# Synchronisation of the layer-1 pooling matmuls with the transposed activation tiles

A Trainium2 kernel in raw Bass, reviewed for correctness before it was run.

## The reference

~~~python
import jax
import jax.numpy as jnp
from jax import lax
import numpy as np
D_MODEL = 1024
BATCH = 1
SEQ = 256
DEPTH = 4
DEC_BATCH = 8
DEC_SEQ = 8
PAST_LEN = 2048
PAGE_SIZE = 128
N_MIXERS = 4
EPS = 1e-6
CHUNK = 128
D_A = D_MODEL
A_GROUPS = 8
A_GDIM = D_A // A_GROUPS
POOL_WINDOWS = (2, 4, 8, 16)
POOL_GROUPS = len(POOL_WINDOWS)
POOL_GDIM = D_MODEL // POOL_GROUPS
POOL_BUF = max(POOL_WINDOWS) - 1
D_C = D_MODEL
CONV_WIDTH = 31
CONV_BUF = CONV_WIDTH - 1
GDN_HEADS = 8
GDN_DK = 128
GDN_DV = 128
GDN_CONV = 4
GDN_BUF = GDN_CONV - 1
GDN_QKV = GDN_HEADS * (2 * GDN_DK + GDN_DV)
GDN_CHUNK = 64
D_FF = 2816
FFN_CONV = 3
FFN_BUF = FFN_CONV - 1
N_A = (DEPTH + 3) // 4
N_B = (DEPTH + 2) // 4
N_C = (DEPTH + 1) // 4
N_D = DEPTH // 4
kernel_name = 'hybrid_chunkmlp_pool_conformer_gdn_step'
F32 = jnp.float32
def rmsnorm(x, g):
    xf = x.astype(F32)
    y = xf * lax.rsqrt(jnp.mean(xf * xf, axis=-1, keepdims=True) + EPS)
    return y.astype(x.dtype) * g
def layernorm(x, g, b):
    xf = x.astype(F32)
    mu = jnp.mean(xf, axis=-1, keepdims=True)
    var = jnp.mean(jnp.square(xf - mu), axis=-1, keepdims=True)
    return ((xf - mu) * lax.rsqrt(var + EPS)).astype(x.dtype) * g + b
def l2norm(x):
    xf = x.astype(F32)
    return (xf * lax.rsqrt(jnp.sum(xf * xf, axis=-1, keepdims=True) + EPS)).astype(x.dtype)
def causal_dwconv(x, buf, w):
    k, c = w.shape
    t = x.shape[1]
    xp = jnp.concatenate([buf.astype(x.dtype), x], axis=1)
    y = lax.conv_general_dilated(xp, w[:, None, :].astype(x.dtype), window_strides=(1,),
                                 padding='VALID', dimension_numbers=('NWC', 'WIO', 'NWC'),
                                 feature_group_count=c)
    return y, xp[:, t:]
def chunk_mlp(h, start_pos, w_in, b_in, ln_g, ln_b, w_s, b_s, w_out):
    bsz, t, _ = h.shape
    u, v = jnp.split(jax.nn.gelu(h @ w_in + b_in), 2, axis=-1)
    v = layernorm(v, ln_g, ln_b)
    n_chunks = -(-t // CHUNK)
    vp = jnp.pad(v, ((0, 0), (0, n_chunks * CHUNK - t), (0, 0)))
    vp = vp.reshape(bsz, n_chunks, CHUNK, A_GROUPS, A_GDIM)
    causal = jnp.tril(jnp.ones((CHUNK, CHUNK), dtype=bool))
    ws = jnp.where(causal, w_s, 0.0)
    mixed = jnp.einsum('gij,bnjgc->bnigc', ws, vp) + b_s.T[None, None, :, :, None]
    mixed = mixed.reshape(bsz, n_chunks * CHUNK, D_A)[:, :t]
    last_start = ((start_pos + t - 1) // CHUNK) * CHUNK - start_pos
    return (u * mixed) @ w_out, v[:, last_start:]
def multiscale_pool(h, buf, start_pos, w_grp, scale):
    bsz, t, _ = h.shape
    hp = jnp.concatenate([buf.astype(h.dtype), h], axis=1)
    cs = jnp.pad(jnp.cumsum(hp.astype(F32), axis=1), ((0, 0), (1, 0), (0, 0)))
    pos = start_pos + jnp.arange(t)
    outs = []
    for gi, win in enumerate(POOL_WINDOWS):
        sl = slice(gi * POOL_GDIM, (gi + 1) * POOL_GDIM)
        hi = cs[:, POOL_BUF + 1:POOL_BUF + 1 + t, sl]
        lo = cs[:, POOL_BUF + 1 - win:POOL_BUF + 1 - win + t, sl]
        cnt = jnp.minimum(pos + 1, win).astype(F32)[None, :, None]
        outs.append((hi - lo) / cnt)
    pooled = jnp.concatenate(outs, axis=-1).astype(h.dtype) - h
    pooled = pooled.reshape(bsz, t, POOL_GROUPS, POOL_GDIM)
    y = jnp.einsum('btgc,gcd->btgd', pooled, w_grp).reshape(bsz, t, D_MODEL) * scale
    return y, hp[:, t:]
def conformer_conv(h, buf, w_pw1, b_pw1, w_dw, b_dw, ln_g, ln_b, w_pw2, b_pw2):
    a, gt = jnp.split(h @ w_pw1 + b_pw1, 2, axis=-1)
    z = a * jax.nn.sigmoid(gt)
    z, new_buf = causal_dwconv(z, buf, w_dw)
    z = jax.nn.silu(layernorm(z + b_dw, ln_g, ln_b))
    return z @ w_pw2 + b_pw2, new_buf
def chunk_gated_delta(q, k, v, g, beta, s0):
    bsz, t, nh, _ = q.shape
    dv = v.shape[-1]
    c = GDN_CHUNK if t >= GDN_CHUNK else t
    n = -(-t // c)
    pad = n * c - t
    def blocks(a):
        a = jnp.pad(a.astype(F32), ((0, 0), (0, pad)) + ((0, 0),) * (a.ndim - 2))
        a = a.reshape((bsz, n, c) + a.shape[2:])
        return jnp.moveaxis(a, (1, 3), (0, 2))
    qb, kb, vb, gb, bb = blocks(q), blocks(k), blocks(v), blocks(g), blocks(beta)
    gc = jnp.cumsum(gb, axis=-1)
    incl = jnp.tril(jnp.ones((c, c), dtype=bool))
    strict = jnp.tril(jnp.ones((c, c), dtype=bool), k=-1)
    decay = jnp.exp(jnp.where(incl, gc[..., :, None] - gc[..., None, :], -jnp.inf))
    k_beta = kb * bb[..., None]
    lmat = jnp.where(strict, jnp.einsum('nbhid,nbhjd->nbhij', k_beta, kb) * decay, 0.0)
    rhs = jnp.concatenate([vb * bb[..., None], k_beta * jnp.exp(gc)[..., None]], axis=-1)
    sol = lax.linalg.triangular_solve(lmat + jnp.eye(c, dtype=F32), rhs, left_side=True,
                                      lower=True, unit_diagonal=True)
    u, w = sol[..., :dv], sol[..., dv:]
    qk = jnp.where(incl, jnp.einsum('nbhid,nbhjd->nbhij', qb, kb) * decay, 0.0)
    def step(s, xs):
        q_c, k_c, u_c, w_c, g_c, qk_c = xs
        v_new = u_c - jnp.einsum('bhck,bhkv->bhcv', w_c, s)
        o_c = (jnp.einsum('bhck,bhkv->bhcv', q_c * jnp.exp(g_c)[..., None], s)
               + jnp.einsum('bhij,bhjv->bhiv', qk_c, v_new))
        g_last = g_c[..., -1]
        s = (s * jnp.exp(g_last)[..., None, None]
             + jnp.einsum('bhck,bhcv->bhkv', k_c * jnp.exp(g_last[..., None] - g_c)[..., None], v_new))
        return s, o_c
    s_final, o = lax.scan(step, s0.astype(F32), (qb, kb, u, w, gc, qk))
    o = jnp.moveaxis(o, (0, 2), (1, 3)).reshape(bsz, n * c, nh, dv)[:, :t]
    return o.astype(q.dtype), s_final.astype(s0.dtype)
def gated_deltanet(h, conv_buf, s0, w_qkv, w_conv, w_ab, dt_bias, a_log, w_g, o_norm_g, w_out):
    bsz, t, _ = h.shape
    qkv, new_buf = causal_dwconv(h @ w_qkv, conv_buf, w_conv)
    qkv = jax.nn.silu(qkv)
    hk = GDN_HEADS * GDN_DK
    q = l2norm(qkv[..., :hk].reshape(bsz, t, GDN_HEADS, GDN_DK)) * (GDN_DK ** -0.5)
    k = l2norm(qkv[..., hk:2 * hk].reshape(bsz, t, GDN_HEADS, GDN_DK))
    v = qkv[..., 2 * hk:].reshape(bsz, t, GDN_HEADS, GDN_DV)
    ab = (h @ w_ab).astype(F32)
    beta = jax.nn.sigmoid(ab[..., :GDN_HEADS])
    g = -jnp.exp(a_log.astype(F32)) * jax.nn.softplus(ab[..., GDN_HEADS:] + dt_bias.astype(F32))
    o, s_new = chunk_gated_delta(q, k, v, g, beta, s0)
    gate = jax.nn.silu(h @ w_g).reshape(bsz, t, GDN_HEADS, GDN_DV)
    o = rmsnorm(o, o_norm_g) * gate
    return o.reshape(bsz, t, GDN_HEADS * GDN_DV) @ w_out, new_buf, s_new
def conv_ffn(h, buf, w_up, w_dw, b_dw, w_down):
    a, b = jnp.split(h @ w_up, 2, axis=-1)
    a, new_buf = causal_dwconv(a, buf, w_dw)
    return (jax.nn.silu(a + b_dw) * b) @ w_down, new_buf
def trunk(x, start_pos, pool_buf, conv_buf, gdnc_buf, gdns, ffn_buf, p):
    chunk_v, pool_new, conv_new, gdnc_new, gdns_new, ffn_new = [], [], [], [], [], []
    for i in range(DEPTH):
        j = i // N_MIXERS
        kind = i % N_MIXERS
        h = rmsnorm(x, p['norm_mix_g'][i])
        if kind == 0:
            y, vr = chunk_mlp(h, start_pos, p['a_w_in'][j], p['a_b_in'][j], p['a_ln_g'][j],
                              p['a_ln_b'][j], p['a_w_s'][j], p['a_b_s'][j], p['a_w_out'][j])
            chunk_v.append(vr)
        elif kind == 1:
            y, nb = multiscale_pool(h, pool_buf[j], start_pos, p['b_w_grp'][j], p['b_scale'][j])
            pool_new.append(nb)
        elif kind == 2:
            y, nb = conformer_conv(h, conv_buf[j], p['c_w_pw1'][j], p['c_b_pw1'][j], p['c_w_dw'][j],
                                   p['c_b_dw'][j], p['c_ln_g'][j], p['c_ln_b'][j],
                                   p['c_w_pw2'][j], p['c_b_pw2'][j])
            conv_new.append(nb)
        else:
            y, nb, ns = gated_deltanet(h, gdnc_buf[j], gdns[j], p['d_w_qkv'][j], p['d_w_conv'][j],
                                       p['d_w_ab'][j], p['d_dt_bias'][j], p['d_a_log'][j],
                                       p['d_w_g'][j], p['d_o_norm_g'][j], p['d_w_out'][j])
            gdnc_new.append(nb)
            gdns_new.append(ns)
        x = x + y
        h = rmsnorm(x, p['norm_ffn_g'][i])
        y, fb = conv_ffn(h, ffn_buf[i], p['f_w_up'][i], p['f_w_dw'][i], p['f_b_dw'][i], p['f_w_down'][i])
        ffn_new.append(fb)
        x = x + y
    x = rmsnorm(x, p['norm_final_g'])
    return (x, jnp.stack(chunk_v), jnp.stack(pool_new), jnp.stack(conv_new), jnp.stack(gdnc_new),
            jnp.stack(gdns_new), jnp.stack(ffn_new))
def setup_inputs(seed: int = 0) -> dict:
    key = jax.random.key(seed)
    ks = list(jax.random.split(key, 48))
    def nrm(shape, scale):
        return scale * jax.random.normal(ks.pop(), shape, F32)
    def gain(shape):
        return 1.0 + nrm(shape, 0.05)
    D = D_MODEL
    H = GDN_HEADS
    dt = jnp.exp(jax.random.uniform(ks.pop(), (N_D, H), F32, np.log(1e-3), np.log(1e-1)))
    a_init = jax.random.uniform(ks.pop(), (N_D, H), F32, 1.0, 16.0)
    return {
        'x_prompt': nrm((BATCH, SEQ, D), 1.0),
        'x_sample': nrm((DEC_BATCH, DEC_SEQ, D), 1.0),
        'state_pool': nrm((N_B, DEC_BATCH, POOL_BUF, D), 1.0),
        'state_conv': nrm((N_C, DEC_BATCH, CONV_BUF, D_C), 0.5),
        'state_gdn_conv': nrm((N_D, DEC_BATCH, GDN_BUF, GDN_QKV), 1.0),
        'state_gdn_S': nrm((N_D, DEC_BATCH, H, GDN_DK, GDN_DV), 0.3),
        'state_ffn_conv': nrm((DEPTH, DEC_BATCH, FFN_BUF, D_FF), 1.0),
        'norm_mix_g': gain((DEPTH, D)),
        'norm_ffn_g': gain((DEPTH, D)),
        'norm_final_g': gain((D,)),
        'a_w_in': nrm((N_A, D, 2 * D_A), D ** -0.5),
        'a_b_in': nrm((N_A, 2 * D_A), 0.02),
        'a_ln_g': gain((N_A, D_A)),
        'a_ln_b': nrm((N_A, D_A), 0.02),
        'a_w_s': nrm((N_A, A_GROUPS, CHUNK, CHUNK), CHUNK ** -0.5),
        'a_b_s': gain((N_A, A_GROUPS, CHUNK)),
        'a_w_out': nrm((N_A, D_A, D), 0.5 * D_A ** -0.5),
        'b_w_grp': nrm((N_B, POOL_GROUPS, POOL_GDIM, POOL_GDIM), POOL_GDIM ** -0.5),
        'b_scale': 0.3 + nrm((N_B, D), 0.05),
        'c_w_pw1': nrm((N_C, D, 2 * D_C), D ** -0.5),
        'c_b_pw1': nrm((N_C, 2 * D_C), 0.02),
        'c_w_dw': nrm((N_C, CONV_WIDTH, D_C), CONV_WIDTH ** -0.5),
        'c_b_dw': nrm((N_C, D_C), 0.02),
        'c_ln_g': gain((N_C, D_C)),
        'c_ln_b': nrm((N_C, D_C), 0.02),
        'c_w_pw2': nrm((N_C, D_C, D), 0.5 * D_C ** -0.5),
        'c_b_pw2': nrm((N_C, D), 0.02),
        'd_w_qkv': nrm((N_D, D, GDN_QKV), D ** -0.5),
        'd_w_conv': nrm((N_D, GDN_CONV, GDN_QKV), 0.5),
        'd_w_ab': nrm((N_D, D, 2 * H), 0.5 * D ** -0.5),
        'd_dt_bias': dt + jnp.log(-jnp.expm1(-dt)),
        'd_a_log': jnp.log(a_init),
        'd_w_g': nrm((N_D, D, H * GDN_DV), D ** -0.5),
        'd_o_norm_g': gain((N_D, GDN_DV)),
        'd_w_out': nrm((N_D, H * GDN_DV, D), 0.5 * (H * GDN_DV) ** -0.5),
        'f_w_up': nrm((DEPTH, D, 2 * D_FF), D ** -0.5),
        'f_w_dw': nrm((DEPTH, FFN_CONV, D_FF), FFN_CONV ** -0.5),
        'f_b_dw': nrm((DEPTH, D_FF), 0.02),
        'f_w_down': nrm((DEPTH, D_FF, D), 0.5 * D_FF ** -0.5),
    }
def reference(x_prompt, x_sample, state_pool, state_conv, state_gdn_conv, state_gdn_S, state_ffn_conv,
              norm_mix_g, norm_ffn_g, norm_final_g,
              a_w_in, a_b_in, a_ln_g, a_ln_b, a_w_s, a_b_s, a_w_out,
              b_w_grp, b_scale,
              c_w_pw1, c_b_pw1, c_w_dw, c_b_dw, c_ln_g, c_ln_b, c_w_pw2, c_b_pw2,
              d_w_qkv, d_w_conv, d_w_ab, d_dt_bias, d_a_log, d_w_g, d_o_norm_g, d_w_out,
              f_w_up, f_w_dw, f_b_dw, f_w_down):
    p = dict(norm_mix_g=norm_mix_g, norm_ffn_g=norm_ffn_g, norm_final_g=norm_final_g,
             a_w_in=a_w_in, a_b_in=a_b_in, a_ln_g=a_ln_g, a_ln_b=a_ln_b, a_w_s=a_w_s, a_b_s=a_b_s,
             a_w_out=a_w_out, b_w_grp=b_w_grp, b_scale=b_scale,
             c_w_pw1=c_w_pw1, c_b_pw1=c_b_pw1, c_w_dw=c_w_dw, c_b_dw=c_b_dw, c_ln_g=c_ln_g,
             c_ln_b=c_ln_b, c_w_pw2=c_w_pw2, c_b_pw2=c_b_pw2,
             d_w_qkv=d_w_qkv, d_w_conv=d_w_conv, d_w_ab=d_w_ab, d_dt_bias=d_dt_bias, d_a_log=d_a_log,
             d_w_g=d_w_g, d_o_norm_g=d_o_norm_g, d_w_out=d_w_out,
             f_w_up=f_w_up, f_w_dw=f_w_dw, f_b_dw=f_b_dw, f_w_down=f_w_down)
    bp = x_prompt.shape[0]
    dt = x_prompt.dtype
    (y_prompt, p_chunk_v, p_pool, p_conv, p_gdn_conv, p_gdn_S, p_ffn) = trunk(
        x_prompt, 0,
        jnp.zeros((N_B, bp, POOL_BUF, D_MODEL), dt),
        jnp.zeros((N_C, bp, CONV_BUF, D_C), dt),
        jnp.zeros((N_D, bp, GDN_BUF, GDN_QKV), dt),
        jnp.zeros((N_D, bp, GDN_HEADS, GDN_DK, GDN_DV), dt),
        jnp.zeros((DEPTH, bp, FFN_BUF, D_FF), dt), p)
    (y_sample, s_chunk_v, s_pool, s_conv, s_gdn_conv, s_gdn_S, s_ffn) = trunk(
        x_sample, PAST_LEN, state_pool, state_conv, state_gdn_conv, state_gdn_S, state_ffn_conv, p)
    return (y_prompt, y_sample, p_chunk_v, s_chunk_v, p_pool, s_pool, p_conv, s_conv,
            p_gdn_conv, s_gdn_conv, p_gdn_S, s_gdn_S, p_ffn, s_ffn)
_drawn_inputs = setup_inputs
def setup_inputs(seed=0):
    import zlib
    import numpy as np
    out = dict(_drawn_inputs(seed))
    spreads = {}
    factors = {'a_ln_b': 2.744, 'c_b_dw': 4.032, 'c_ln_b': 7.648, 'd_o_norm_g': 4.71, 'f_b_dw': 4.227}
    for name, (base, spread) in spreads.items():
        noise = np.random.default_rng([zlib.crc32(name.encode()), seed]).standard_normal(out[name].shape)
        drawn = base * np.exp(spread * noise) if base else spread * noise
        out[name] = jnp.asarray(drawn.astype(out[name].dtype))
    for name, factor in factors.items():
        out[name] = (out[name] * factor).astype(out[name].dtype)
    return out
~~~

## The kernel before

This version passed the check below.

Parts that the change does not touch are left out, as marked.

~~~python
from contextlib import ExitStack
import concourse.bass as bass
from concourse import mybir
F32 = mybir.dt.float32
F32R = mybir.dt.float32r
ACT = mybir.ActivationFunctionType
ALU = mybir.AluOpType
P = 128
D = 1024
KT = D // P
SEQ, NB, DEC = 256, 8, 8
NT = SEQ + NB * DEC
DEPTH = 4
DFF = 2816
FT = DFF // P
PARTS = ((0, 6), (6, 11), (11, 17), (17, 22))
EPS = 1e-6
SLOTS = 4
ARENA = 10984
CONVW = 31
PETAPS = (12, 12, 12, 12, 12, 12, 12, 14)
POOLW = (2, 4, 8, 16)
CHUNK = 64
CHUNKS = SEQ // CHUNK
TW = 3 * P
HEADS = 8
UNIT = KT * P
def padded(h):
    return h + SEQ + NB * (h + DEC)
FW, PW, CW, QW = padded(2), padded(15), padded(30), padded(3)
# ... lines 31 to 38 left out
COL, NCOL = _columns()
PHASES = []
# ... lines 41 to 51 left out
UNITS = _u
# ... lines 53 to 83 left out
def trunk_kernel(nc, t, out, layers=DEPTH):
    ctx = ExitStack()
    with ctx:
        def sb(name, shape, dt=F32):
            return ctx.enter_context(nc.sbuf_tensor(name, shape, dt))
        def sem(name):
            return ctx.enter_context(nc.semaphore(name))
        bank = [ctx.enter_context(nc.psum_tensor(f"bank{i}", [P, 512], F32)) for i in range(8)]
# ... lines 92 to 97 left out
        X = sb("X", [P, KT * NT])
# ... lines 99 to 107 left out
        R = sb("R", [P, NT])
# ... lines 109 to 122 left out
        M = sb("M", [P, ARENA])
# ... lines 124 to 142 left out
        band_steps, band_ready, band_scaled = sem("band_steps"), sem("band_ready"), sem("band_scaled")
        x_turned, xT_ready, p_turned, pT_ready = sem("x_turned"), sem("xT_ready"), sem("p_turned"), sem("pT_ready")
        colsum_done, colstd_ready = sem("colsum_done"), sem("colstd_ready")
        r_ready, pool_state = sem("r_ready"), sem("pool_state")
# ... lines 147 to 200 left out
        BW = 2 * P + 16 + 2 * NB * DEC
# ... lines 202 to 226 left out
        SS = two(NB * P)
# ... lines 228 to 231 left out
        WQ = two(2 * NT)
        VN = two(CHUNKS * P)
# ... lines 234 to 241 left out
        VX = bx
# ... lines 243 to 251 left out
        scr_g = nc.dram_tensor("scr_g", [HEADS, 2, NT], F32).ap()
        scr_n = nc.dram_tensor("scr_n", [2 * HEADS, NT], F32).ap()
        GDN_STORED = 18 + 1 + 2 * HEADS
        ZEROS = 9 + len(zeroed)
        BETA, GC, KDEC, EG = 0, 32, 64, 96
        C_BETA, C_GC, C_KDEC, C_EG, C_BEG = (HEADS * i for i in range(5))
# ... lines 258 to 263 left out
        G_READY, RW_READY, RN_READY, ROWS_READY = 3, 4, 5, 6
        GT_READY, RW_READY_A = 5, 7
        PAIR_STEPS = 46
        block = ctx.enter_context(nc.Block())
        NORMS = 2 * layers
        phases = [p for p in PHASES if p[1] < layers]
        LAST = START[phases[-1][0], phases[-1][1]] + phases[-1][2]
# ... lines 271 to 408 left out
        def _(pool):
# ... lines 410 to 449 left out
                    pool.tensor_tensor(QT[x], QT[x], mincl[:, 0:NT], ALU.mult).then_inc(qt_ready, 1)
                for k in range(4):
                    split_lo(b * 4 + (u0 + 4 + k), k, UNIT)
                for x in range(2):
                    h = b * 2 + x
                    pool.wait_ge(sv_done, h + 1)
                    last = sampled(eg[x][:, SEQ:NT])[:, :, DEC - 1:DEC].to_broadcast([P, NB, P])
                    pool.tensor_tensor(sampled(SS[x]), sampled(SS[x]), last, ALU.mult).then_inc(sdec_ready, 1)
                for x in range(2):
                    h = b * 2 + x
                    pool.wait_ge(vns_ready, h + 1)
                    pool.tensor_tensor(sampled(VX[x]), bcast(VNs[x], NB, P),
                                       mseq.rearrange("p (b t) -> p b t", t=1).to_broadcast([P, NB, P]),
                                       ALU.mult).then_inc(vx_ready, 1)
            def pooling_bands(g):
                w, B = POOLW[g], band[g]
                x, y = B[:, BAND0:BAND1], B[:, BAND1:BANDN]
                n, o = B[0:64, BANDN:BANDO], B[0:120, BANDO:BW]
                G.mark(pool.memset(B[:, 16:BW], 1.0 / w))
                G.mark(pool.tensor_copy(B[:, 0:16], par[:, COL["inv"] + 16 * g:COL["inv"] + 16 * g + 16]))
                G.wait()
                G.mark(pool.affine_select(out=x, in_=x, compare_op=ALU.is_ge, fill=0.0, base=0,
                                          pattern=[[1, P + 16]], channel_multiplier=-1))
                G.mark(pool.affine_select(out=y, in_=y, compare_op=ALU.is_ge, fill=0.0, base=0,
                                          pattern=[[1, P]], channel_multiplier=-1))
                n3, o3 = sampled(n), sampled(o)
                G.mark(pool.affine_select(out=n3, in_=n3, compare_op=ALU.is_ge, fill=0.0, base=0,
                                          pattern=[[DEC, NB], [1, DEC]], channel_multiplier=-1))
                G.mark(pool.affine_select(out=o3, in_=o3, compare_op=ALU.is_ge, fill=0.0, base=w - 16,
                                          pattern=[[-15, NB], [-1, DEC]], channel_multiplier=1))
                G.wait()
                G.mark(pool.affine_select(out=x, in_=x, compare_op=ALU.is_ge, fill=0.0, base=w - 1,
                                          pattern=[[-1, P + 16]], channel_multiplier=1))
                G.mark(pool.affine_select(out=y, in_=y, compare_op=ALU.is_ge, fill=0.0, base=w - 1,
                                          pattern=[[-1, P]], channel_multiplier=1))
                G.mark(pool.affine_select(out=n3, in_=n3, compare_op=ALU.is_ge, fill=0.0, base=0,
                                          pattern=[[-DEC, NB], [0, DEC]], channel_multiplier=1))
                pool.affine_select(out=o3, in_=o3, compare_op=ALU.is_ge, fill=0.0, base=14,
                                   pattern=[[15, NB], [0, DEC]], channel_multiplier=-1).then_inc(band_ready, 1)
                G.wait()
                G.mark(pool.affine_select(out=n3, in_=n3, compare_op=ALU.is_ge, fill=0.0, base=w - 1,
                                          pattern=[[-DEC, NB], [-1, DEC]], channel_multiplier=1))
                pool.tensor_tensor(x[:, 0:P], x[:, 0:P], ident[:, :], ALU.subtract).then_inc(band_ready, 1)
                pool.tensor_tensor(y, y, ident[:, :], ALU.subtract).then_inc(band_ready, 1)
                G.wait()
                pool.tensor_tensor(n, n, ident[0:64, 0:64], ALU.subtract).then_inc(band_ready, 1)
            def pool_states():
                pool.wait_ge(r_ready, 1)
                pool.wait_ge(pool_in, 16)
                pool.wait_ge(g_hi, KT * 3)
                x = Gf[:, :].rearrange("p (m t) -> p m t", t=NT)
                new = pnew.rearrange("p (m t) -> p m t", t=135)
                old = pst.rearrange("p (m b t) -> p m b t", b=NB, t=15)
                pool.tensor_tensor(new[:, :, 0:15], x[:, :, SEQ - 15:SEQ], R[:, SEQ - 15:SEQ]
                                   .rearrange("p (m t) -> p m t", m=1).to_broadcast([P, KT, 15]),
                                   ALU.mult).then_inc(pool_state, 1)
                for b in range(NB):
                    ins = pool.tensor_tensor(new[:, :, 22 + 15 * b:30 + 15 * b], x[:, :, SEQ + DEC * b:SEQ + DEC * (b + 1)],
                                             R[:, SEQ + DEC * b:SEQ + DEC * (b + 1)]
                                             .rearrange("p (m t) -> p m t", m=1).to_broadcast([P, KT, DEC]), ALU.mult)
                ins.then_inc(pool_state, 1)
                for b in range(NB):
                    ins = pool.tensor_copy(new[:, :, 15 + 15 * b:22 + 15 * b], old[:, :, b, 8:15])
                ins.then_inc(pool_state, 1)
            G = Steps(pool, band_steps)
            for name, l, n, w in phases:
                u0, first = START[name, l], 0
                if name == "a_in":
                    for k in range(4):
                        split_lo(k, k, w)
                    first = 1
                    pool.wait_ge(mix_in, 48)
                    for ap, width in ((wsT, 128), (wbd, 64)):
                        v = ap.rearrange("p (g i) -> p g i", i=width)
                        pool.affine_select(out=v, in_=v, compare_op=ALU.is_ge, fill=0.0, base=0,
                                           pattern=[[0, KT], [1, width]], channel_multiplier=-1)\
                            .then_inc(consts, 1)
                if name == "d_out":
                    first = 1
                if name == "d_vg":
                    for k in range(4):
                        split_lo(u0 + k, k, UNIT)
                    gdn_pair(0)
                    with pool.Fori(1, 4) as b:
                        gdn_pair(b)
                    continue
                if name == "c_pw1":
                    pool.wait_ge(par_in, 16)
                    for m in range(KT):
                        conv_weights(m)
                    continue
                if name == "f_up" and l == 0:
                    for b in range(n // 4):
                        for k in range(4):
                            split_lo(b * 4 + u0 + k, k, w)
                        if b in (2, 4, 6, 8):
                            pooling_bands(b // 2 - 1)
                    continue
                if name == "b_grp":
                    for k in range(4):
                        if k == 2:
                            pool_states()
                        split_lo(u0 + k, k, w)
                    first = 1
                with pool.Fori(first, n // 4) as b:
                    for k in range(4):
                        split_lo(b * 4 + (u0 + k), k, w or down_cols(k))
                if name == "d_ab":
                    pool.wait_ge(stored, 16 * 18)
                    pool.wait_ge(std_ready, 7)
                    for ap in zeroed:
                        pool.memset(ap, 0.0).then_inc(consts, 1)
                if name == "f_up" and l == 1 and l + 1 < layers:
                    pool.wait_ge(stored, 32)
                    if True:
                        pool.memset(zpad.rearrange("p (m c) -> p m c", c=CW)[:, :, 0:30], 0.0).then_inc(consts, 1)
        @block.tensor
        def _(pe):
            def unit(u, k, hh, hl, dst, tiles, start=True, stop=True, ready=None):
                pe.wait_ge(hi_ready, u + 1)
                pe.wait_ge(half_ready, u + 1)
                for n, kt in enumerate(tiles):
                    if n == len(tiles) // 2:
                        pe.wait_ge(lo_ready, u + 1)
                    if ready:
                        pe.wait_ge(ready[0], ready[1] + kt + 1)
                    h, lo = tile_of(hh, kt), tile_of(hl, kt)
                    wh, wl = whi[k][:, n * P:(n + 1) * P], wlo[k][:, n * P:(n + 1) * P]
                    nc.tensor.matmul(dst, wh, h, start=start and n == 0, stop=False)
                    nc.tensor.matmul(dst, wh, lo, start=False, stop=False)
                    ins = nc.tensor.matmul(dst, wl, h, start=False, stop=stop and n == len(tiles) - 1)
                ins.then_inc(unit_done, 1)
            def in_unit(u, k, ready=None):
                if not isinstance(u, int) or u > 2:
                    pe.wait_ge(evac, u - 2)
                unit(u, k, Gh, Gl, acc[k][:, 0:NT], range(KT), ready=ready)
            def norm_stat(e):
                pe.wait_ge(ssq_ready, KT * (e + 1))
                if e == 0:
                    pe.wait_ge(consts, 1)
                nc.tensor.matmul(stat[:, 0:NT], ones[:, :], ssq[:, :], start=True, stop=True).then_inc(stat_done, 1)
            def ln_stat_sum(n):
                pe.wait_ge(ln_sum, n)
                nc.tensor.matmul(stat[:, 0:NT], ones[:, :], ssq[:, :], start=True, stop=True).then_inc(ln_stat, 1)
            def first_body(name, l, e):
                u0 = START[name, l]
                in_unit(u0, 0, (g_ready, gains(e)))
                norm_stat(e)
                for k in range(1, 4):
                    in_unit(u0 + k, k)
            def more_bodies(name, l, first, end):
                u0 = START[name, l]
                with pe.Fori(first, end) as b:
                    for k in range(4):
                        in_unit(b * 4 + (u0 + k), k)
            def out_phase(name, l, tiles_of):
                u0, h0 = START[name, l], htile(l, False)
                for m in range(KT):
                    pe.wait_ge(evac, u0 + m - 2)
                    unit(u0 + m, m % 4, Hh, Hl, acc[m % 4][:, 0:NT], tiles_of(m), ready=(h_ready, h0))
            def down_phase(l):
                u0, h0 = START["f_down", l], htile(l, True)
                def out_tile(u, i, free, ready=None):
                    pe.wait_ge(evac, free)
                    for q, (a, z) in enumerate(PARTS):
                        unit(u + q, q, Hh, Hl, acc[i][:, 0:NT], range(a, z), q == 0, q == 3, ready)
                out_tile(u0, 0, u0 - 3, (h_ready, h0))
                out_tile(u0 + 4, 1, u0)
                if l == 0:
                    for m in range(2, KT):
                        out_tile(u0 + 4 * m, m % 2, u0 + 4 * (m - 1))
                        if m == KT - 2:
                            turn_pool_state()
                        turn_x(m - 2)
                    return
                with pe.Fori(1, 4) as b:
                    for i in range(2):
                        u = b * 8 + (u0 + 4 * i)
                        out_tile(u, i, u - 4)
            def turn_x(m):
                pe.wait_ge(g_hi, 2 * KT + m + 1)
                if m >= 2:
                    pe.wait_ge(xT_ready, m - 1)
                x, dst = tile_of(Gf, m), mixb[m % 2]
                nc.tensor.transpose(dst[:, 0:128], x[:, 0:128], ident[:, :])
                nc.tensor.transpose(dst[:, 128:256], x[:, 128:256], ident[:, :])
                nc.tensor.transpose(dst[0:64, 256:384], x[:, 256:320], ident[:, :]).then_inc(x_turned, 1)
            def turn_pool_state():
                pe.wait_ge(pool_in, 16)
                for m in range(KT):
                    ins = nc.tensor.transpose(acc[2 + m // 4][0:120, m % 4 * P:(m % 4 + 1) * P], tile_of(pst, m, 120), ident[:, :])
                ins.then_inc(p_turned, 1)
            def column_sums():
                pe.wait_ge(ssq_ready, KT * 3)
                nc.tensor.matmul(mixb[2][:, 0:1], ssq[:, 0:128], ones[:, 0:1], start=True, stop=True)
                nc.tensor.matmul(mixb[2][:, 1:2], ssq[:, 128:256], ones[:, 0:1], start=True, stop=True)
                nc.tensor.matmul(mixb[2][0:64, 2:3], ssq[:, 256:320], ones[:, 0:1], start=True, stop=True).then_inc(colsum_done, 1)
            def pool_tile(m):
                g, dst = m // 2, mixb[m % 2]
                B, C, px = bandr[g], band[g], pstT[:, m * P:(m + 1) * P]
                pe.wait_ge(xT_ready, KT)
                pe.wait_ge(pT_ready, 2)
                pe.wait_ge(band_scaled, 3 * (g + 1))
                if m >= 2:
                    pe.wait_ge(h_ready, htile(1, False) + m - 1)
                nc.tensor.matmul(dst[:, 128:256], xT[m][:, 128:256], B[:, BAND1:BANDN], start=True, stop=False)
                nc.tensor.matmul(dst[:, 128:144], xT[m][:, 0:128], B[:, 128:144], start=False, stop=True)
                nc.tensor.matmul(dst[:, 0:128], xT[m][:, 0:128], B[:, 0:128], start=True, stop=True)
                nc.tensor.matmul(dst[:, 256:320], px, C[0:120, BANDO:BW], start=True, stop=False)
                nc.tensor.matmul(dst[:, 256:320], xT[m][0:64, 256:384], B[0:64, BANDN:BANDO], start=False, stop=True)\
                    .then_inc(h_mid, 1)
            def ffn(l):
                first_body("f_up", l, 2 * l + 1)
                more_bodies("f_up", l, 1, 11)
                down_phase(l)
            first_body("a_in", 0, 0)
            for k in range(4):
                in_unit(4 + k, k)
            in_unit(8, 0)
            in_unit(9, 1)
            ln_stat_sum(1)
            for k in range(2, 6):
                in_unit(8 + k, k % 4)
            ln_stat_sum(2)
            for k in range(6, 8):
                in_unit(8 + k, k % 4)
            pe.wait_ge(consts, 8)
            def v_transposes(g):
                pe.wait_ge(v_ready, g + 1)
                if g >= 2:
                    pe.wait_ge(vtok_ready, g - 1)
                v, dst = tile_of(V3, g), mixb[g % 2]
                nc.tensor.transpose(dst[:, 0:128], v[:, 0:128], ident[:, :])
                nc.tensor.transpose(dst[:, 128:256], v[:, 128:256], ident[:, :])
                nc.tensor.transpose(dst[0:64, 256:384], v[:, 256:320], ident[:, :]).then_inc(vT_done, 1)
            def position_mix(g):
                pe.wait_ge(vtok_ready, g + 1)
                if g >= 1:
                    pe.wait_ge(mix_read, g)
                vt, w, dst = vtok[g % 2], wsT[:, g * 128:(g + 1) * 128], mixb[2]
                nc.tensor.matmul(dst[:, 0:128], vt[:, 0:128], w, start=True, stop=True)
                nc.tensor.matmul(dst[:, 128:256], vt[:, 128:256], w, start=True, stop=True)
                nc.tensor.matmul(dst[:, 256:320], vt[0:64, 256:384], wbd[:, g * 64:(g + 1) * 64],
                                 start=True, stop=True).then_inc(mixed, 1)
            v_transposes(0)
            for g in range(KT):
                if g + 1 < KT:
                    v_transposes(g + 1)
                position_mix(g)
            out_phase("a_out", 0, lambda m: range(KT))
            ffn(0)
            if layers > 1:
                turn_x(KT - 2)
                column_sums()
                turn_x(KT - 1)
                norm_stat(2)
                u0 = START["b_grp", 1]
                pool_tile(0)
                pool_tile(1)
                for m in range(KT):
                    if m + 2 < KT:
                        pool_tile(m + 2)
                    pe.wait_ge(evac, u0 + m - 2)
                    unit(u0 + m, m % 4, Hh, Hl, acc[m % 4][:, 0:NT], (m // 2 * 2, m // 2 * 2 + 1),
                         ready=(h_ready, htile(1, False)))
                ffn(1)
            if layers > 2:
                u0 = START["c_pw1", 2]
                def glu_units(m):
                    for v in range(2):
                        u = u0 + 2 * m + v
                        if m == 0:
                            pe.wait_ge(evac, u0 - 4 * (1 - v))
                        else:
                            pe.wait_ge(evac, u - 1)
                            pe.wait_ge(z_ready, m)
                        unit(u, u % 4, Gh, Gl, acc[v][:, 0:NT], range(KT), ready=(g_ready, gains(4)) if m + v == 0 else None)
                        if m + v == 0:
                            norm_stat(4)
                def conv_taps_of(m):
                    pe.wait_ge(rep_ready, m + 1)
                    pe.wait_ge(diag_ready, m + 1)
                    if m >= 2:
                        pe.wait_ge(conv_read, m - 1)
                    i = m % 2
                    for n in range(PETAPS[m]):
                        ins = nc.tensor.matmul(mixb[i][:, 0:NT], diag[i][:, n * P:(n + 1) * P],
                                               windows(i, CONVW - PETAPS[m] + n), start=n == 0, stop=n == PETAPS[m] - 1)
                    ins.then_inc(conv_done, 1)
                def conv_mean(m):
                    pe.wait_ge(conv_read, m + 1)
                    ins = nc.tensor.matmul(acc[2][:, 0:NT], ones[:, :], tile_of(Z3, m), start=m == 0, stop=m == KT - 1)
                    if m == KT - 1:
                        ins.then_inc(mean_done, 1)
                glu_units(0)
                for m in range(KT):
                    if m < KT - 1:
                        glu_units(m + 1)
                        if m >= 1:
                            conv_mean(m - 1)
                    conv_taps_of(m)
                conv_mean(KT - 2)
                conv_mean(KT - 1)
                for m in range(KT):
                    pe.wait_ge(csq_ready, m + 1)
                    ins = nc.tensor.matmul(acc[3][:, 0:NT], ones[:, :], sq[m % 2][:, 0:NT], start=m == 0, stop=m == KT - 1)
                    ins.then_inc(csq_read, 1)
                out_phase("c_pw2", 2, lambda m: range(KT))
                ffn(2)
            if layers > 3:
                u0 = START["d_ab", 3]
                pe.wait_ge(evac, u0 - 4)
                for q in range(4):
                    unit(u0 + q, q, Gh, Gl, acc[3][:, 0:NT], range(2 * q, 2 * q + 2), q == 0, q == 3, (g_ready, gains(6)))
                norm_stat(6)
                def l2_sum(n, i):
                    pe.wait_ge(l2sq_ready, n + 1)
                    for c in range(3):
                        at = n + 16 * c
                        dst = mixb[0][:, at:at + 1] if isinstance(at, int) else mixb[0][:, bass.ds(at, 1)]
                        ins = nc.tensor.matmul(dst, sq[i][:, c * P:(c + 1) * P], ones[:, 0:1], start=True, stop=True)
                    ins.then_inc(l2sums, 1)
                def turn(dst, src, n=3, w=P):
                    for c in range(n):
                        ins = nc.tensor.transpose(dst[0:w, c * P:(c + 1) * P], src[:, c * w:(c + 1) * w], ident[:, :])
                    return ins
                u0 = START["d_qk", 3]
                for k in range(4):
                    pe.wait_ge(evac, u0 - 4 if k < 3 else u0)
                    unit(u0 + k, k, Gh, Gl, acc[k][:, 0:NT], range(KT))
                    if k == 1:
                        pe.wait_ge(consts, ZEROS)
                        pe.wait_ge(ab_v, G_READY)
                        turn(mixb[1], G1).then_inc(ab_t, 1)
                    if k == 3:
                        l2_sum(0, 0)
                pe.wait_ge(ab_a, GT_READY)
                for c in range(3):
                    ins = nc.tensor.matmul(mixb[2][:, c * P:(c + 1) * P], gT[:, c * P:(c + 1) * P],
                                           mincl[:, c * P:(c + 1) * P], start=True, stop=True)
                ins.then_inc(ab_t, 1)
                with pe.Fori(1, 4) as b:
                    for k in range(4):
                        in_unit(b * 4 + (u0 + k), k)
                        l2_sum(b * 4 + (k - 3), (k + 1) % 2)
                l2_sum(13, 1)
                l2_sum(14, 0)
                l2_sum(15, 1)
                pe.wait_ge(ab_v, RW_READY)
                pe.wait_ge(ab_a, RW_READY_A)
                turn(mixb[1], RW).then_inc(ab_t, 1)
                pe.wait_ge(ab_v, RN_READY)
                turn(mixb[2], rnc, w=16).then_inc(ab_t, 1)
                def gdn_pair(b):
                    u0 = START["d_vg", 3]
                    if not isinstance(b, int):
                        pe.wait_ge(ss_ready, b * 2 - 1)
                        pe.wait_ge(osd_ready, b * 2 - 1)
                    for k in range(4):
                        in_unit(b * 4 + (u0 + k), k)
                    T3 = range(3)
                    def T(ap, c, w=P):
                        return ap[:, c * P:c * P + w]
                    for x in range(2):
                        h, (ba, bb, bc, bd) = b * 2 + x, bank[4 * x:4 * x + 4]
                        if x == 0:
                            pe.wait_ge(evac, b * 4 + (u0 + 4))
                            if isinstance(b, int):
                                pe.wait_ge(ab_v, ROWS_READY)
                                pe.wait_ge(std_ready, 7)
                        pe.wait_ge(kb_ready, h + 1)
                        for c in T3:
                            nc.tensor.matmul(T(ba, c, (P, P, 64)[c]), T(kh[x], c), T(kb[x], c, (P, P, 64)[c]),
                                             start=True, stop=True)
                        for c in T3:
                            ins = nc.tensor.matmul(T(bb, c, (P, P, 64)[c]), T(kh[x], c), T(qh[x], c, (P, P, 64)[c]),
                                                   start=True, stop=True)
                        ins.then_inc(kk_done, 1)
                        turn(bc, kh[x])
                        pe.wait_ge(silu_ready, h + 1)
                        turn(bd, vf[x]).then_inc(kv_turned, 1)
                    for x in range(2):
                        pe.wait_ge(tt_ready, b * 2 + (x + 1))
                        turn(bank[4 * x], TT[x]).then_inc(t_turned, 1)
                    for lev in range(5):
                        n = 3 if lev < 2 else 2
                        for x in range(2):
                            ba = bank[4 * x]
                            if lev == 0:
                                pe.wait_ge(t_ready, b * 2 + (x + 1))
                            else:
                                pe.wait_ge(inv_ready, b * 10 + (2 * (lev - 1) + x + 1))
                            for c in range(n):
                                ins = nc.tensor.matmul(T(ba, c), T(LT[x], c), T(Tm[x], c), start=True, stop=True)
                            ins.then_inc(lt_done, 1)
                        for x in range(2):
                            bb, bc = bank[4 * x + 1:4 * x + 3]
                            pe.wait_ge(b_ready, b * 10 + (2 * lev + x + 1))
                            if lev == 0:
                                pe.wait_ge(kv_scaled, b * 2 + (x + 1))
                            for c in range(n):
# ... lines 851 to 924 left out
        def _(act):
# ... lines 926 to 1000 left out
            def x_columns(m):
                act.wait_ge(x_turned, m + 1)
                nc.scalar.activation(xT[m][:, 0:256], mixb[m % 2][:, 0:256], ACT.Copy)
                nc.scalar.activation(xT[m][0:64, 256:384], mixb[m % 2][0:64, 256:384], ACT.Copy).then_inc(xT_ready, 1)
            def ffn(l):
                act.wait_ge(fst_in, 16 * (l + 1))
# ... lines 1007 to 1218 left out
        def _(dve):
            S = Steps(dve, dve_steps)
# ... lines 1221 to 1291 left out
            def ffn(l):
                factor(std_ready, 2 * l + 2)
                up_body(l, 0, True)
                S_PER = 2 * 4
# ... lines 1296 to 1377 left out
            if layers > 1:
# ... lines 1379 to 1383 left out
                for g in range(4):
                    B, C = band[g], bandr[g]
# ... lines 1386 to 1796 left out
OUTS = {"y": (P, KT * NT), "chunk_v": (P, KT, 192), "pool": (P, KT * 135), "conv_p": (KT, P, 30),
# ... lines 1798 to 1818 left out
def kernel(**inputs):
# ... lines 1820 to 1825 left out
    args = {n: nc.dram_tensor("in_" + n, a.shape, _mybir.dt.from_np(a.dtype), kind="ExternalInput").ap()
            for n, a in t.items()}
    outs = {n: nc.dram_tensor("out_" + n, shape, _mybir.dt.float32, kind="ExternalOutput").ap()
# ... lines 1829 to 1833 left out
~~~

## The change

Each pooling tile multiplies one transposed activation tile `xT[m]` by the scaled band matrices. The tensor engine used to hold every pooling tile until all eight transposed tiles had been copied out by the scalar engine. The new wait asks only for the tile that this pooling step consumes, so early pooling tiles can start while later ones are still being evacuated.

~~~diff
--- before.py
+++ after.py
@@ -646,9 +646,9 @@
                 nc.tensor.matmul(mixb[2][0:64, 2:3], ssq[:, 256:320], ones[:, 0:1], start=True, stop=True).then_inc(colsum_done, 1)
             def pool_tile(m):
                 g, dst = m // 2, mixb[m % 2]
                 B, C, px = bandr[g], band[g], pstT[:, m * P:(m + 1) * P]
-                pe.wait_ge(xT_ready, KT)
+                pe.wait_ge(xT_ready, m + 1)
                 pe.wait_ge(pT_ready, 2)
                 pe.wait_ge(band_scaled, 3 * (g + 1))
                 if m >= 2:
                     pe.wait_ge(h_ready, htile(1, False) + m - 1)
~~~

## The check

The check is the build for the chip, then a run in the instruction-level simulator with its race detector on. The run must end, and the outputs must be finite and agree with the reference within bounds. The ways it can end:

A. it passes
B. a data race: two accesses to the same memory (SBUF, PSUM or DRAM) that nothing orders, a PSUM bank conflict among them
C. a semaphore race: a wait that different increments can meet, or an increment or clear that is not ordered with a wait and can change what the wait sees
D. deadlock or hang: instructions wait on each other for ever, whether the build finds the cycle, the simulator stops, or the run times out
E. NaN or inf turns up in an output or on the way
F. wrong values: finite, but they differ from the reference by more than the check allows
G. a read of memory that was never written or still holds another tile's data, or an access out of bounds
H. the build refuses the kernel: no space, an operand or instruction that the hardware rules do not allow, or a check of the builder such as low-precision accumulation
I. the chip stops the program with an error

## The review, before the run

The edit turns `pe.wait_ge(xT_ready, KT)` into `pe.wait_ge(xT_ready, m + 1)`. Two things hung on the old wait: the operand `xT[m]`, and the PSUM banks `mixb[0]` and `mixb[1]`, which `turn_x` and `pool_tile` share.

**Operand.** `x_columns(m)` writes `xT[m]` with two activations and increments `xT_ready` on the second. The scalar engine is the only visible producer and runs in tile order, so a count of m+1 means tiles 0..m are complete. Reading `xT[m]` after that count is safe. No unwritten read appears: `pool_tile` uses partitions 0:64 of columns 256:384, which is what `x_columns` writes.

**Banks.** The tensor order is `turn_x(6)`, `column_sums()`, `turn_x(7)`, `norm_stat(2)`, `pool_tile(0)`, `pool_tile(1)`.
- `turn_x(6)` writes `mixb[0]`. `x_columns(6)` reads it and raises `xT_ready` to 7.
- `turn_x(7)` writes `mixb[1]`. `x_columns(7)` reads it and raises `xT_ready` to 8.
- Inside `turn_x(7)` the engine waits for `xT_ready >= 6`, so 6 is the highest count it has proved.
- `pool_tile(0)` overwrites `mixb[0]`, which needs count 7, and now asks for 1.
- `pool_tile(1)` overwrites `mixb[1]`, which needs count 8, and now asks for 2.

Both new waits are already satisfied by the count of 6. The direct guard against overwriting a bank the scalar engine still reads is gone.

**Can another wait supply the order?**
- `pT_ready >= 2` follows `turn_pool_state`, issued before `turn_x(4)`. Its evacuation can finish long before `x_columns(7)`.
- `band_scaled >= 3` follows the vector engine's band scaling, which should follow `colstd_ready`. If the scalar engine issues the column standard deviation after `x_columns(7)`, in-order completion covers both banks.
- The tensor engine deliberately issues `column_sums()` before `turn_x(7)`. A matching scalar order is `x_columns(6)`, column deviation, `x_columns(7)`. Then `band_scaled` covers bank 0 only, and nothing visible orders `x_columns(7)` before `pool_tile(1)`. That scalar code is not shown.
- If the vector engine waited for the row deviation of norm 2 before scaling, that could also cover it. `R` is needed by `pool_states` and no visible band operation, so this is less likely.
- `norm_stat(2)` waits only on `ssq_ready`, which says nothing about the reads of `mixb` in `x_columns(6)` and `x_columns(7)`.

The conflicting accesses would be the matmul into `dst[:, 128:256]` of `mixb[1]` and the activation reading `mixb[1][:, 0:256]`. The Trainium skill's PSUM page says that a tensor write and a scalar read in one bank and quadrant must be kept apart by a semaphore, since the hardware reports a collision instead of stalling. Timing may hide the overlap, because band scaling takes several vector instructions, but a race detector needs an ordering.

**Later tiles.** For m >= 2, `h_ready >= htile(1, False) + m - 1` orders reuse after the consumer of `pool_tile(m-2)`. Tiles 6 and 7 wait for counts 7 and 8, which is enough for their operands.

**Checked and found safe.**
- Semaphore counts: eight increments, the largest wait is 8, and no clear or second producer is visible.
- Deadlock: every wait is weaker than or equal to the old one, so no new cycle can form.
- Shapes, dtypes, accumulation flags and instruction legality are unchanged.
- `mixb[2]`, used by the column sums, is not written by `pool_tile`.
- Arithmetic is unchanged if the order holds.

The place that deserves the least trust is `pool_tile(1)` writing `mixb[1]` against `x_columns(7)`, then `pool_tile(0)` against `x_columns(6)`.

Chances: A 25%, B 69%, C 1%, D 1%, E 0.5%, F 2%, G 1%, H 0.2%, I 0.3%.

Forecast: B

## The result

The version failed with a data race.

~~~text
PsumBankConflict: PSUM bank conflict (core 0): PE WRITE(bank6) and the earlier Activation READ(bank6) both use PSUM bank 6, partitions 0-31, and nothing orders them: the earlier instruction is Activation instruction #302 and engine PE is only synchronized with Activation instructions through #300. Two engines may not access one 2048-byte PSUM bank within the same 32-partition quadrant at the same time, reads included and whether or not their bytes overlap (here partitions 0-63 on Activation and 0-127 on PE): the bank is one single-ported RAM per partition and the hardware does not arbitrate. On trn2 the NEFF runs to completion and NRT reports TRAINIUM_NC_ERROR_TYPE_PSUM_COLLISION (NRT_EXEC_COMPLETED_WITH_ERR, code 1004), a colliding read can return corrupted data and a colliding Activation or DVE write is mostly dropped; measured for every pairing of a PE write, an Activation read or write and a DVE read or write in one block, clean across quadrants and across banks. Order the two with a semaphore wait, or put them on different banks. (neuron-cc's scheduler fences such pairs, in a pass concourse does not run; Tile serializes the accesses to each PSUM bank.)
Prior Instruction I-8982 : ACT Activation out=[dt.float32@M_set+4984:[[10984, 64], [1, 128]]] in=[dt.float32@bank6_set+256:[[512, 64], [1, 128]], 0, 1, 0] func=ActivationFunctionType.Copy  update:S[xT_ready]++1
Current Instruction I-4019 :  PE Matmult wait:S[band_scaled]>=3 out=[dt.float32@bank6_set+128:[[512, 128], [1, 128]]] in=[dt.float32@M_set+7880:[[10984, 128], [1, 128]], dt.float32@M_set+2552:[[10984, 128], [1, 128]]] start_tensor_calc=True stop_tensor_calc=False tile_size=(128, 128) tile_position=(0, 0) 
~~~

## The repair

A later version passed the same check. Against the failing version:

~~~diff
--- before.py
+++ after.py
@@ -641,19 +641,19 @@
                 ins.then_inc(p_turned, 1)
             def column_sums():
                 pe.wait_ge(ssq_ready, KT * 3)
                 nc.tensor.matmul(mixb[2][:, 0:1], ssq[:, 0:128], ones[:, 0:1], start=True, stop=True)
                 nc.tensor.matmul(mixb[2][:, 1:2], ssq[:, 128:256], ones[:, 0:1], start=True, stop=True)
                 nc.tensor.matmul(mixb[2][0:64, 2:3], ssq[:, 256:320], ones[:, 0:1], start=True, stop=True).then_inc(colsum_done, 1)
             def pool_tile(m):
                 g, dst = m // 2, mixb[m % 2]
                 B, C, px = bandr[g], band[g], pstT[:, m * P:(m + 1) * P]
-                pe.wait_ge(xT_ready, m + 1)
+                pe.wait_ge(xT_ready, min(KT, KT - 1 + m))
                 pe.wait_ge(pT_ready, 2)
                 pe.wait_ge(band_scaled, 3 * (g + 1))
                 if m >= 2:
                     pe.wait_ge(h_ready, htile(1, False) + m - 1)
                 nc.tensor.matmul(dst[:, 128:256], xT[m][:, 128:256], B[:, BAND1:BANDN], start=True, stop=False)
                 nc.tensor.matmul(dst[:, 128:144], xT[m][:, 0:128], B[:, 128:144], start=False, stop=True)
                 nc.tensor.matmul(dst[:, 0:128], xT[m][:, 0:128], B[:, 0:128], start=True, stop=True)
                 nc.tensor.matmul(dst[:, 256:320], px, C[0:120, BANDO:BW], start=True, stop=False)
                 nc.tensor.matmul(dst[:, 256:320], xT[m][0:64, 256:384], B[0:64, BANDN:BANDO], start=False, stop=True)\
~~~

## Why

Around the layer-1 pooling, `mixb[0]` and `mixb[1]` serve two users. `turn_x(m)` transposes a tile of `Gf` into `mixb[m % 2]`, and the scalar engine empties that bank in `x_columns(m)`. `pool_tile(m)` then uses the same pair as accumulators. The old `pe.wait_ge(xT_ready, KT)` did two jobs. It proved that the operand `xT[m]` existed, and that all eight transposes had been read out of the banks. For the first pooling tiles the new `m + 1` keeps only the first.

The last tensor steps before pooling are `turn_x(KT - 2)`, `column_sums()`, `turn_x(KT - 1)`, `norm_stat(2)`, `pool_tile(0)` and `pool_tile(1)`. `turn_x(6)` fills `mixb[0]`, whose read-out raises `xT_ready` to 7. `turn_x(7)` fills `mixb[1]`, whose read-out raises it to 8. Inside `turn_x(7)` the line `pe.wait_ge(xT_ready, m - 1)` proves a count of 6. Pooling tiles 0 and 1 now ask for 1 and 2, which add nothing. For this count to prove their banks empty, it would have to be 7 and 8.

The message fits this. The prior access is an Activation Copy of 64 partitions by 128 columns from `bank6_set+256`, updating `xT_ready`. That is the second copy in `x_columns`. The current access is a matmul into `bank6_set+128` with start set and stop clear, waiting on `S[band_scaled]>=3`. That is the first matmul of `pool_tile` with `g` = 0, so `m` is 0 or 1.

Addresses help to choose. The copy's tile starts at 4984 − 256 = 4728, and the matmul's `xT` tile at 2552 − 128 = 2424. The difference is 2304, six tiles of `TW` = 384, so the pair is `xT[m]` and `xT[m+6]`. Suppose the arena packs `pst` (960), `pnew` (1080), `xT` (3072), the transposed pool state (1024) and four bands of 400 in that order. Then `xT[0]` starts at 2040 and `bandr[0]` at 7736. The second operand begins at 7736 + 144 = 7880, as printed. On that layout `m` is 1, and the pair is `pool_tile(1)` against `x_columns(7)`. The layout lines are left out, so this is inference.

The wait on `band_scaled` did not supply the missing order: the tool says PE is synchronised with Activation only through #300, and the read is #302.

The one repaired line is `pe.wait_ge(xT_ready, min(KT, KT - 1 + m))`. It asks for 7 at `m` = 0 and for 8 from `m` = 1 on. Seven means `x_columns(6)` has emptied `mixb[0]`; eight means `x_columns(7)` has emptied `mixb[1]`. The increment sits on the second copy and the scalar queue is in order, so both copies are covered. This cures the fault, since the missing order itself is restored. From `m` = 2 on the value equals the old one and is already met after tile 1. Reuse there is ordered by `h_ready`, which did not change. The operands, the band waits and the arithmetic have nothing to do with the fault.

Not settled: whether `pool_tile(0)` was ordered in the failing version through some other chain, and what instruction #300 is. A version with only tile 1 raised to 8 is not run.

## On a chip

It could do harm on a chip: the Trainium skill's page "PSUM — Partial Sum Buffer" reports that a tensor write and a scalar read in one bank and quadrant are not arbitrated, that the run ends with status 1004, and that the reader mostly gets wrong data, here values of `xT`. Whether the two really overlap in time in this kernel is not shown, since other waits may delay the matmul long enough.

## The review in hindsight

The review was right. The deciding step was to ask what else the old count protected, and to treat the shared PSUM pair as a second resource beside the operand. It then counted: "so 6 is the highest count it has proved", against needs of 7 and 8.

It also tested whether `band_scaled` could stand in. It saw from `column_sums()` preceding `turn_x(7)` that the scalar work behind that wait might end before `x_columns(7)`. That singled out `pool_tile(1)` against `x_columns(7)`, which the address arithmetic supports.

One detail differs. The review named the activation reading `mixb[1][:, 0:256]`; the tool named the second copy, of 64 partitions at column 256. The same missing wait covers both.

## What to carry to other kernels

When a wait is loosened to the count that an operand needs, list everything else the old count ordered, above all the release of a PSUM bank that the waiting instruction overwrites. Work out the needed count from the last reader of the destination as well as from the producer of the source; where one semaphore counts both, wait for at least the larger, and where they signal different semaphores, check that each is waited for. Between two engines, disjoint columns in PSUM are no defence: a bank within a quadrant must be ordered as a whole, reads included.
